# A change to a kernel

A Trainium2 kernel in Tile. Each change is traced through the code before it is run; then its result is given, and at the end why.

## The inputs

From the reference program:

~~~python
D_MODEL = 1024
BATCH = 1
SEQ = 512
DEPTH = 2
HEAD_DIM = 64
HEADS_A = 8
VDIM_A = 2 * HEAD_DIM
WIDTH_A = HEADS_A * VDIM_A
DILATED_GROUPS = ((128, 1), (512, 4), (2048, 16))
N_GROUPS_B = 3
HEADS_PER_GROUP_B = 4
HEADS_B = N_GROUPS_B * HEADS_PER_GROUP_B
WIDTH_B = HEADS_PER_GROUP_B * HEAD_DIM
D_FF = 4 * D_MODEL
ROPE_THETA = 500000.0
ROT_FRACTION = 4
Q_BLOCK = 128
EPS = 1e-6
NEG_INF = -1e30
Q_A_COLS = HEADS_A * 2 * HEAD_DIM
K_A_COLS = HEADS_A * 2 * HEAD_DIM
V_A_COLS = HEADS_A * VDIM_A
QKV_B_COLS = HEADS_B * HEAD_DIM
GATE_COLS = 2 * D_MODEL
IN_COLS = Q_A_COLS + K_A_COLS + V_A_COLS + 3 * QKV_B_COLS + GATE_COLS
IN_SPLITS = (
    Q_A_COLS,
    Q_A_COLS + K_A_COLS,
    Q_A_COLS + K_A_COLS + V_A_COLS,
    Q_A_COLS + K_A_COLS + V_A_COLS + QKV_B_COLS,
    Q_A_COLS + K_A_COLS + V_A_COLS + 2 * QKV_B_COLS,
    Q_A_COLS + K_A_COLS + V_A_COLS + 3 * QKV_B_COLS,
)
kernel_name = "hybrid_diffattn_dilated_encoder"
def setup_inputs(seed: int = 0) -> dict:
    key = jax.random.key(seed)
    ks = jax.random.split(key, 20)
    D = D_MODEL
    nrm = lambda k, shape, s: jax.random.normal(k, shape, jnp.float32) * s
    x = nrm(ks[0], (BATCH, SEQ, D), 1.0)
    c = nrm(ks[1], (BATCH, D), 1.0)
    offsets = jax.random.randint(ks[2], (BATCH, 1), 0, 1024, dtype=jnp.int32)
    positions = (jnp.arange(SEQ, dtype=jnp.int32)[None, :] + offsets).astype(jnp.int32)
    return {
        "x": x,
        "c": c,
        "positions": positions,
        "ada_w": nrm(ks[3], (DEPTH, D, 6 * D), D ** -0.5),
        "ada_b": nrm(ks[4], (DEPTH, 6 * D), 0.02),
        "norm_mix_g": 1.0 + nrm(ks[5], (DEPTH, D), 0.02),
        "norm_mlp_g": 1.0 + nrm(ks[6], (DEPTH, D), 0.02),
        "w_in": nrm(ks[7], (DEPTH, D, IN_COLS), D ** -0.5),
        "qk_gain_a": 1.0 + nrm(ks[8], (DEPTH, 2, HEAD_DIM), 0.02),
        "lambda_a": nrm(ks[9], (DEPTH, 4, HEAD_DIM), 0.1),
        "subln_g_a": 1.0 + nrm(ks[10], (DEPTH, VDIM_A), 0.02),
        "qk_gain_b": 1.0 + nrm(ks[11], (DEPTH, 2, HEAD_DIM), 0.02),
        "w_branch_a": nrm(ks[12], (DEPTH, WIDTH_A, D), WIDTH_A ** -0.5),
        "w_branch_b": nrm(ks[13], (DEPTH, WIDTH_B, D), WIDTH_B ** -0.5),
        "gate_bias": nrm(ks[14], (DEPTH, GATE_COLS), 0.02),
        "w_out": nrm(ks[15], (DEPTH, D, D), D ** -0.5),
        "w_mlp_up": nrm(ks[16], (DEPTH, D, D_FF), D ** -0.5),
        "w_mlp_down": nrm(ks[17], (DEPTH, D_FF, D), D_FF ** -0.5),
    }
def setup_inputs(seed=0):
    import zlib
    import numpy as np
    out = dict(_drawn_inputs(seed))
    spreads = {}
    factors = {'norm_mix_g': 8.0,
     'norm_mlp_g': 2.74,
     'qk_gain_a': 8.0,
     'lambda_a': 8.0,
     'subln_g_a': 8.0,
     'qk_gain_b': 8.0,
     'gate_bias': 8.0}
    for name, (base, spread) in spreads.items():
        noise = np.random.default_rng([zlib.crc32(name.encode()), seed]).standard_normal(out[name].shape)
        drawn = base * np.exp(spread * noise) if base else spread * noise
        out[name] = __import__('jax').numpy.asarray(drawn.astype(out[name].dtype))
    for name, factor in factors.items():
        out[name] = (out[name] * factor).astype(out[name].dtype)
    return out
~~~

## The kernel

This version passes the check below.

~~~python
import math
from contextlib import ExitStack
import numpy as np
import concourse.bass as bass
import concourse.tile as tile
from concourse import mybir
from concourse._compat import with_exitstack
F32 = mybir.dt.float32
R32 = mybir.dt.float32r
BF = mybir.dt.bfloat16
I32 = mybir.dt.int32
AF = mybir.ActivationFunctionType
OP = mybir.AluOpType
AX = mybir.AxisListType
DEPTH = 2
D = 1024
NT = 4
KT = 8
HEADS = 8
NFF = 32
FCH = 4
EPS = 1e-6
NEG = -1e30
ROT = 16
THETA = 500000.0
NB_Q = 14
def _pi_parts():
    two_pi = 2.0 * math.pi
    c1 = round(two_pi * 2.0 ** 8) / 2.0 ** 8
    c2 = round((two_pi - c1) * 2.0 ** 19) / 2.0 ** 19
    c3 = two_pi - c1 - c2
    return c1, c2, c3
@with_exitstack
def trunk(ctx, tc, x, c, pos, ada_w, ada_b, g_mix, g_mlp, w_qkv, w_gate, gain_a, gain_b, lam_a,
          subln, w_ba, w_bb, gate_b, w_out, w_up, w_down, out):
    nc = tc.nc
    pool = lambda name, bufs=1, space=bass.MemoryType.SB: ctx.enter_context(
        tc.tile_pool(name=name, bufs=bufs, space=space))
    PS = bass.MemoryType.PSUM
    consts = pool("consts")
    smallp = pool("small", 24)
    bigp = pool("big", 24)
    rawp = pool("raw", 4)
    wp = pool("w", 5)
    halfp = pool("half", 10)
    pp = pool("p", 2)
    sp = pool("scr", 2)
    accp = pool("acc", 3, PS)
    ssp = pool("ss", 1, PS)
    tpp = pool("tp", 2, PS)
    pvp = pool("pv", 1, PS)
    dram = pool("dram", 1, bass.MemoryType.DRAM)
    def nosync(after, before):
        tc.add_manual_dep(after.ins, before.ins.name,
                          mybir.DependencyInfo(mybir.DependencyClass.NoSync,
                                               mybir.DependencyReason.DATA), reason="order")
    small = lambda shape, name: smallp.tile(shape, F32, name=name, tag="s")
    chain = {"on": False, "last": None}
    def pe(ins):
        if chain["on"] and chain["last"] is not None:
            nosync(ins, chain["last"])
        chain["last"] = ins
        return ins
    matmul = lambda *a, **k: pe(nc.tensor.matmul(*a, **k))
    transpose = lambda *a: pe(nc.tensor.transpose(*a))
    big = lambda shape, dt, name: bigp.tile(shape, dt, name=name, tag="big")
    acc = lambda: accp.tile([128, 512], F32, name="acc", tag="acc")
    tps = lambda: tpp.tile([128, 4, 128], F32, name="tp", tag="tp")
    cbc = consts.tile([128, D], F32, name="cbc")
    nc.sync.dma_start(cbc, bass.AP(tensor=c.tensor, offset=c.offset, ap=[[0, 128], [1, D]]))
    ii = sp.tile([128, 128], F32, name="ii", tag="sq")
    nc.gpsimd.iota(ii, pattern=[[-1, 128]], base=0, channel_multiplier=1,
                   allow_small_or_imprecise_dtypes=True)
    identr = consts.tile([128, 128], R32, name="identr")
    nc.vector.tensor_scalar(identr, ii, 0.0, None, op0=OP.is_equal)
    ident = identr.bitcast(F32)
    half_neg = consts.tile([128, 8], F32, name="half_neg")
    nc.vector.memset(half_neg, -0.5)
    xr = {}
    def load_x(t, src):
        xt = big([128, D], F32, "xt")
        nc.sync.dma_start(xt, src[t])
        return xt
    modT, nscale, nlam, sg, gb = {}, {}, {}, {}, {}
    for l in range(DEPTH):
        modT[l] = consts.tile([128, 48], F32, name=f"modT{l}")
    silu_i = [nc.scalar.activation(cbc, cbc, AF.Silu)]
    adab = {}
    for l in range(DEPTH):
        adab[l] = consts.tile([128, 48], F32, name=f"adab{l}")
        nc.sync.dma_start(adab[l], ada_b[l])
    def ada(l, j):
        raw = rawp.tile([128, D], F32, name="raw", tag="raw")
        nc.sync.dma_start(raw, ada_w[l, j])
        nc.vector.tensor_tensor_reduce(raw, raw, cbc, 1.0, adab[l][:, j:j + 1], OP.mult, OP.add,
                                       modT[l][:, j:j + 1])
    gnorm = {}
    for l in range(DEPTH):
        for m, src in ((0, g_mix), (1, g_mlp)):
            gnorm[l, m] = consts.tile([128, KT], F32, name=f"gn{l}{m}")
            nc.sync.dma_start(gnorm[l, m], src[l])
    post = consts.tile([128, NT], I32, name="post")
    nc.sync.dma_start(post, pos)
    lamt, gaint = {}, {}
    for l in range(DEPTH):
        lamt[l] = sp.tile([128, 4, 64], F32, name="lamt", tag="y")
        nc.sync.dma_start(lamt[l], bass.AP(tensor=lam_a.tensor, offset=lam_a.offset + l * 256,
                                           ap=[[0, 128], [1, 256]]))
        gaint[l] = consts.tile([128, 2, 2, 64], F32, name=f"gain{l}")
        for i, g in enumerate((gain_a, gain_b)):
            nc.sync.dma_start(gaint[l][:, i], bass.AP(tensor=g.tensor, offset=g.offset + l * 128,
                                                      ap=[[0, 128], [1, 128]]))
        sg[l] = consts.tile([128, 1], F32, name=f"sg{l}")
        nc.sync.dma_start(sg[l], subln[l])
        gb[l] = consts.tile([128, 16], F32, name=f"gb{l}")
        nc.sync.dma_start(gb[l], gate_b[l])
    lam_init = {l: 0.8 - 0.6 * math.exp(-0.3 * l) for l in range(DEPTH)}
    for l in range(DEPTH):
        d2 = small([128, 2], "d2")
        lj = sp.tile([128, 2, 64], F32, name="lj", tag="sq")
        lv = lamt[l].rearrange("p (a b) d -> p a b d", b=2)
        nc.vector.tensor_mul(lj, lv[:, :, 0], lv[:, :, 1])
        nc.vector.reduce_sum(d2, lj, axis=AX.X)
        e2 = small([128, 2], "e2")
        silu_i.append(nc.scalar.activation(e2, d2, AF.Exp))
        nlam[l] = consts.tile([128, 1], F32, name=f"nlam{l}")
        nc.vector.tensor_sub(nlam[l], e2[:, 1:2], e2[:, 0:1])
        nc.vector.tensor_scalar(nlam[l], nlam[l], -lam_init[l], None, op0=OP.add)
        nc.vector.tensor_scalar(sg[l], sg[l], 1.0 - lam_init[l], None, op0=OP.mult)
    posf = consts.tile([128, NT], F32, name="posf")
    nc.vector.tensor_copy(posf, post)
    inv_freq = (THETA ** (-np.arange(0, ROT, 2) / ROT)).astype(np.float32)
    ang = consts.tile([128, NT, 8], F32, name="ang")
    for i in range(8):
        nc.vector.tensor_scalar(ang[:, :, i], posf, float(inv_freq[i]), None, op0=OP.mult)
    magic = 1.5 * 2.0 ** 23
    kk = consts.tile([128, NT, 8], F32, name="kk")
    ka = consts.tile([128, NT, 8], F32, name="ka")
    kb = consts.tile([128, NT, 8], F32, name="kb")
    nc.vector.tensor_scalar(kk, ang, 1.0 / (2.0 * math.pi), magic, op0=OP.mult, op1=OP.add)
    nc.vector.tensor_scalar(kk, kk, -magic, None, op0=OP.add)
    nc.vector.tensor_scalar(ka, kk, 1.0 / 2048.0, magic, op0=OP.mult, op1=OP.add)
    nc.vector.tensor_scalar(ka, ka, -magic, 2048.0, op0=OP.add, op1=OP.mult)
    nc.vector.tensor_sub(kb, kk, ka)
    for cp in _pi_parts():
        for kx in (ka, kb):
            nc.vector.scalar_tensor_tensor(ang, kx, -float(cp), ang, op0=OP.mult, op1=OP.add)
    lim = 3.1415925
    nc.vector.tensor_scalar(ang, ang, lim, -lim, op0=OP.min, op1=OP.max)
    sn = consts.tile([128, NT, 8], F32, name="sn")
    cs = consts.tile([128, NT, 8], F32, name="cs")
    silu_i.append(nc.scalar.activation(sn, ang, AF.Sin))
    nc.vector.scalar_tensor_tensor(kk, ang, -1.0, ang, op0=OP.mult, op1=OP.min)
    nc.vector.tensor_scalar(kk, kk, math.pi / 2.0, None, op0=OP.add)
    silu_i.append(nc.scalar.activation(cs, kk, AF.Sin))
    nsn = consts.tile([128, NT, 8], F32, name="nsn")
    nc.vector.tensor_scalar(nsn, sn, -1.0, None, op0=OP.mult)
    GT = consts.tile([128, NT, 4, 64], F32, name="GT")
    ST = consts.tile([128, NT, 2, 4, 16], F32, name="ST")
    def tables(l):
        g = gaint[l]
        nc.gpsimd.tensor_scalar(g[:, :, 0], g[:, :, 0], 0.125, None, op0=OP.mult)
        g4 = g.rearrange("p a b d -> p (a b) d")
        nc.gpsimd.tensor_copy(GT, g4[:, None].to_broadcast([128, NT, 4, 64]))
        for hf in range(2):
            nc.gpsimd.tensor_mul(
                GT[:, :, :, 8 * hf:8 * hf + 8],
                g4[:, None, :, 8 * hf:8 * hf + 8].to_broadcast([128, NT, 4, 8]),
                cs[:, :, None].to_broadcast([128, NT, 4, 8]))
            for ab in range(2):
                for qk in range(2):
                    nc.gpsimd.tensor_mul(
                        ST[:, :, ab, 2 * qk:2 * qk + 2, 8 * hf:8 * hf + 8],
                        g[:, ab, qk, 8 - 8 * hf:16 - 8 * hf][:, None, None].to_broadcast([128, NT, 2, 8]),
                        (nsn, sn)[hf][:, :, None].to_broadcast([128, NT, 2, 8]))
    mask0 = consts.tile([128, 7, 128], BF, name="mask0")
    mask12 = consts.tile([128, 2, 128], BF, name="mask12")
    def masks():
        ii = sp.tile([128, 128], F32, name="ii", tag="sq")
        nc.gpsimd.iota(ii, pattern=[[-1, 128]], base=0, channel_multiplier=1,
                       allow_small_or_imprecise_dtypes=True)
        mf = pp.tile([128, 7, 128], F32, name="mf", tag="p")
        nc.gpsimd.iota(mf, pattern=[[-1, 7], [-4, 128]], base=3, channel_multiplier=4,
                       allow_small_or_imprecise_dtypes=True)
        nc.vector.scalar_tensor_tensor(mf, mf, -1.0, mf, op0=OP.mult, op1=OP.max)
        nc.vector.tensor_scalar(mask0, mf, 64.0, NEG, op0=OP.is_gt, op1=OP.mult)
        nc.vector.scalar_tensor_tensor(mf[:, 0], ii, -1.0, ii, op0=OP.mult, op1=OP.max)
        nc.vector.tensor_scalar(mask12[:, 0], mf[:, 0], 64.0, NEG, op0=OP.is_gt, op1=OP.mult)
        nc.vector.tensor_scalar(mf[:, 1], ii, 0.25, magic, op0=OP.mult, op1=OP.add)
        nc.vector.tensor_scalar(mf[:, 1], mf[:, 1], -magic, -4.0, op0=OP.add, op1=OP.mult)
        nc.vector.tensor_add(mf[:, 1], mf[:, 1], ii)
        nc.vector.tensor_scalar(mf[:, 1], mf[:, 1], 0.0, -1.0, op0=OP.is_equal, op1=OP.add)
        nc.vector.tensor_scalar(mask12[:, 1], mf[:, 1], -NEG, None, op0=OP.mult)
    def split_w(src, n=1024, scale=None):
        raw = rawp.tile([128, 1024], F32, name="raw", tag="raw")
        nc.sync.dma_start(raw[:, :n], src)
        hi = wp.tile([128, 1024], R32, name="wh", tag="wh")
        lo = wp.tile([128, 1024], R32, name="wl", tag="wl")
        if scale is None:
            nc.scalar.activation(hi[:, :n], raw[:, :n], AF.Copy)
            nc.vector.tensor_sub(lo[:, :n], raw[:, :n], hi[:, :n].bitcast(F32))
        else:
            nc.scalar.activation(hi[:, :n], raw[:, :n], AF.Copy, scale=scale)
            nc.vector.scalar_tensor_tensor(lo[:, :n], raw[:, :n], scale, hi[:, :n].bitcast(F32),
                                           op0=OP.mult, op1=OP.subtract)
        return hi, lo
    def mm3(o, sh, sl, mh, ml, start, stop):
        matmul(o, sh, mh, start=start, stop=False)
        matmul(o, sh, ml, start=False, stop=False)
        matmul(o, sl, mh, start=False, stop=stop)
    def rsq(o, a, n):
        nc.gpsimd.tensor_scalar(a, a, EPS, None, op0=OP.add)
        nc.gpsimd.tensor_tensor(o, a, half_neg[:, :n], op=OP.pow)
    def norm(l, m, t, xt, aT, hT):
        n = pp.tile([128, D], F32, name="n", tag="p")
        ms = small([128, 1], "ms")
        rs = small([128, 1], "rs")
        nc.scalar.activation(n, xt, AF.Square, scale=1.0 / 32.0, accum_out=ms)
        rsq(rs, ms, 1)
        nc.scalar.activation(n, xt, AF.Copy, scale=rs)
        bT = modT[l][:, 24 * m:24 * m + 8]
        for q in range(2):
            tp = tps()
            for k in range(4):
                transpose(tp[:, k], n[:, (4 * q + k) * 128:(4 * q + k + 1) * 128], ident)
            h32 = sp.tile([128, 4, 128], F32, name="h32", tag="f512", bufs=6)
            for k in range(4):
                kt = 4 * q + k
                cols = slice(128 * t, 128 * t + 128)
                nc.vector.tensor_scalar(h32[:, k], tp[:, k], aT[:, kt:kt + 1], bT[:, kt:kt + 1],
                                        op0=OP.mult, op1=OP.add)
                nc.scalar.activation(hT[kt][:, 0, cols], h32[:, k], AF.Copy)
                nc.vector.tensor_sub(hT[kt][:, 1, cols], h32[:, k], hT[kt][:, 0, cols].bitcast(F32))
    def affine(l, m):
        aT = small([128, KT], "aT")
        sc = modT[l][:, 24 * m + 8:24 * m + 16]
        nc.vector.scalar_tensor_tensor(aT, sc, 1.0, gnorm[l, m], op0=OP.add, op1=OP.mult)
        return aT
    def grow(l, m):
        g = pp.tile([128, D], F32, name="grow", tag="p")
        for q in range(2):
            tp = tps()
            for k in range(4):
                j = 24 * m + 16 + 4 * q + k
                transpose(tp[:, k], modT[l][:, j:j + 1].to_broadcast([128, 128]), ident)
            nc.scalar.activation(g[:, 512 * q:512 * q + 512], tp.rearrange("p a b -> p (a b)"), AF.Copy)
        return g
    def qkv(l, p, ab, hT):
        w, kv = [], []
        def load(i):
            w.append(split_w(w_qkv[l, p, i], 768))
        def begin():
            kv.extend([big([128, 2, 512], R32, "q2"), big([128, 2, 512], R32, "k2"),
                       halfp.tile([128, 512], R32, name="kl", tag="half"),
                       halfp.tile([128, NT, 128], F32, name="v", tag="half")])
        def slot(t):
            st = {}
            tk = slice(128 * t, 128 * t + 128)
            def part(k0, k1):
                if k0 == 0:
                    if t == 0:
                        begin()
                    st["ps"] = acc()
                for kt in range(k0, k1):
                    wh, wl = w[kt // 2]
                    cw = slice(384 * (kt % 2), 384 * (kt % 2) + 384)
                    mm3(st["ps"][:, :384], hT[kt][:, 0, tk], hT[kt][:, 1, tk], wh[:, cw], wl[:, cw],
                        kt == 0, kt == KT - 1)
                if k1 == KT:
                    st["T"] = after(st["ps"])
            def after(ps):
                v = kv[3]
                ps4 = ps[:, :256].rearrange("p (a d) -> p a d", d=64)
                sq = sp.tile([128, 4, 64], F32, name="sq", tag="sq")
                nc.scalar.activation(sq, ps4, AF.Square, scale=0.125)
                ms = small([128, 4], "ms4")
                rs = small([128, 4], "rs4")
                nc.vector.reduce_sum(ms, sq, axis=AX.X)
                rsq(rs, ms, 4)
                y = sp.tile([128, 4, 64], F32, name="y", tag="y")
                g = GT[:, t, 2 * ab:2 * ab + 2][:, :, None].to_broadcast([128, 2, 2, 64])
                nc.vector.tensor_mul(y.rearrange("p (a b) d -> p a b d", b=2),
                                     ps4.rearrange("p (a b) d -> p a b d", b=2), g)
                sw = sp.tile([128, 4, 2, 8], F32, name="sw")
                nc.vector.tensor_mul(sw, ps4[:, :, :16].rearrange("p a (h d) -> p a h d", h=2)[:, :, ::-1],
                                     ST[:, t, ab].rearrange("p a (h d) -> p a h d", h=2))
                nc.scalar.activation(v[:, t], ps[:, 256:384], AF.Copy)
                nc.gpsimd.tensor_add(y[:, :, :16], y[:, :, :16], sw.rearrange("p a h d -> p a (h d)"))
                nc.vector.tensor_mul(y, y, rs[:, :, None].to_broadcast([128, 4, 64]))
                T = sp.tile([128, 10, 64], R32, name="T", tag="T", bufs=3)
                nc.scalar.activation(T[:, 0:4:3], y[:, 0:2], AF.Copy)
                nc.scalar.activation(T[:, 4:8].rearrange("p (a b) d -> p a b d", b=2),
                                     y[:, 2:4, None].to_broadcast([128, 2, 2, 64]), AF.Copy)
                nc.vector.tensor_sub(T[:, 1:3], y[:, 0:2], T[:, 0:4:3].bitcast(F32))
                nc.vector.tensor_sub(T[:, 8:10], y[:, 2:4], T[:, 4:8:2].bitcast(F32))
                return T.rearrange("p a d -> p (a d)")
            def turn():
                q2, k2, kl, _ = kv
                tp = tps()
                for i in range(4):
                    transpose(tp[:, i].bitcast(R32), st["T"][:, 128 * i:128 * i + 128], identr)
                nc.scalar.activation(q2[:, :, tk], tp[:, 0:2], AF.Copy)
                nc.scalar.activation(k2[:, :, tk], tp[:, 2:4], AF.Copy)
                tp = tps()
                transpose(tp[:, 0].bitcast(R32), st["T"][:, 512:640], identr)
                nc.vector.tensor_copy(kl[:, tk], tp[:, 0])
            return {"parts": [lambda: part(0, 3), lambda: part(3, 6), lambda: part(6, 8)], "turn": turn}
        return {"kv": kv, "load": load, "slots": [slot(t) for t in range(NT)]}
    last_exp = [None]
    def scores(o, c, qt, kv, ks):
        q2, k2, kl, _ = kv
        matmul(o, q2[:, c, qt], k2[:, c, ks], start=True, stop=False)
        r = slice(64 * c, 64 * c + 64)
        matmul(o, q2[r, c, qt], kl[r, ks], start=False, stop=True)
    def to_T(src, dst):
        tp = tps()
        for t in range(NT):
            transpose(tp[:, t], src[:, t], ident)
        tpf = tp.rearrange("p a b -> p (a b)")
        nc.scalar.activation(dst[:, 0], tpf, AF.Copy)
        nc.vector.tensor_sub(dst[:, 1], tpf, dst[:, 0].bitcast(F32))
    def att_a(l, kv, oaT):
        st = {}
        def begin():
            st["pv"] = pvp.tile([128, NT, 128], F32, name="pv", tag="pv")
            st["r0"] = small([128, NT], "r0")
        def tile_(t):
            u = {}
            qt = slice(128 * t, 128 * t + 128)
            def score():
                s = ssp.tile([128, 2, 512], F32, name="s", tag="s")
                for cc in range(2):
                    scores(s[:, cc], cc, qt, kv, slice(0, 512))
                nm = small([128, 2], "nm")
                nc.vector.reduce_max(nm, s, axis=AX.X, negate=True)
                p = u["p"] = pp.tile([128, 2, 512], F32, name="p", tag="p")
                sm = small([128, 2], "sm")
                for cc in range(2):
                    last_exp[0] = nc.scalar.activation(p[:, cc], s[:, cc], AF.Exp, bias=nm[:, cc:cc + 1],
                                                       accum_out=sm[:, cc:cc + 1])
                r2 = small([128, 2], "r2")
                nc.vector.reciprocal(r2, sm)
                rho = small([128, 1], "rho")
                nc.vector.scalar_tensor_tensor(rho, sm[:, 0:1], nlam[l], r2[:, 1:2], op0=OP.mult,
                                               op1=OP.mult)
                if t == 0:
                    begin()
                nc.gpsimd.tensor_copy(st["r0"][:, t:t + 1], r2[:, 0:1])
                nc.vector.scalar_tensor_tensor(p[:, 0], p[:, 1], rho, p[:, 0], op0=OP.mult, op1=OP.add)
            def turn():
                tp = tps()
                for k in range(4):
                    transpose(tp[:, k], u["p"][:, 0, 128 * k:128 * k + 128], ident)
                u["wT"] = sp.tile([128, 4, 128], F32, name="wT", tag="f512", bufs=6)
                nc.scalar.activation(u["wT"], tp, AF.Copy)
            def value():
                for k in range(4):
                    matmul(st["pv"][:, t], u["wT"][:, k], kv[3][:, k], start=k == 0, stop=k == 3)
                if t == NT - 1:
                    after()
            return [score, turn, value] + ([lambda: to_T(st["o"], oaT)] if t == NT - 1 else [])
        def after():
            pv, r0 = st["pv"], st["r0"]
            so = small([128, NT], "so")
            o = st["o"] = sp.tile([128, NT, 128], F32, name="o", tag="f512", bufs=6)
            for t in range(NT):
                nc.scalar.activation(o[:, t], pv[:, t], AF.Square, scale=r0[:, t:t + 1],
                                     accum_out=so[:, t:t + 1])
            nc.gpsimd.tensor_scalar(so, so, 1.0 / 128.0, EPS, op0=OP.mult, op1=OP.add)
            f = small([128, NT], "f")
            nc.gpsimd.tensor_tensor(f, so, half_neg[:, :NT], op=OP.pow)
            nc.gpsimd.tensor_mul(f, f, r0)
            nc.vector.tensor_mul(o, pv, f[:, :, None].to_broadcast([128, NT, 128]))
        return [tile_(t) for t in range(NT)]
    def att_b(kvs, obT):
        st = {}
        def begin():
            st["pv"] = pvp.tile([128, NT, 2, 64], F32, name="pvb", tag="pv")
            st["sum"] = small([128, NT, 2], "sall")
        def tile_(t, hd):
            u = {}
            qt = slice(128 * t, 128 * t + 128)
            hc = slice(64 * hd, 64 * hd + 64)
            def score():
                if t == 0 and hd == 0:
                    begin()
                s = ssp.tile([128, 2, 512], F32, name="s", tag="s")
                scores(s[:, 0], hd, qt, kvs[0], slice(0, 512))
                for g in (1, 2):
                    scores(s[:, 1, 128 * g - 128:128 * g], hd, qt, kvs[g], qt)
                e = u["e"] = pp.tile([128, 6, 128], F32, name="e", tag="p")
                n1 = small([128, 1], "n1")
                n2 = small([128, 1], "n2")
                nc.vector.tensor_tensor_reduce(
                    e[:, 0:4].rearrange("p a b -> p (a b)"), s[:, 0],
                    mask0[:, 3 - t:7 - t].rearrange("p a b -> p (a b)"),
                    -1.0, 1e38, OP.add, OP.min, n1)
                nc.vector.tensor_tensor_reduce(
                    e[:, 4:6].rearrange("p a b -> p (a b)"), s[:, 1, 0:256],
                    mask12.rearrange("p a b -> p (a b)"), -1.0, n1, OP.add, OP.min, n2)
                last_exp[0] = nc.scalar.activation(e, e, AF.Exp, bias=n2, scale=-1.0,
                                                   accum_out=st["sum"][:, t, hd:hd + 1])
            def turn():
                u["wT"] = []
                for a, n in ((0, 4), (4, 2)):
                    tp = tps()
                    for k in range(n):
                        transpose(tp[:, k], u["e"][:, a + k], ident)
                    wt = sp.tile([128, 4, 128], F32, name="wT", tag="f512", bufs=6)
                    nc.scalar.activation(wt[:, :n], tp[:, :n], AF.Copy)
                    u["wT"].append(wt)
            def value():
                pv = st["pv"]
                for k in range(4):
                    matmul(pv[:, t, hd], u["wT"][0][:, k], kvs[0][3][:, k, hc], start=k == 0, stop=False)
                for g in (1, 2):
                    matmul(pv[:, t, hd], u["wT"][1][:, g - 1], kvs[g][3][:, t, hc],
                           start=False, stop=g == 2)
                if t == NT - 1 and hd == 1:
                    after()
            return [score, turn, value] + ([lambda: to_T(st["o"], obT)] if t == NT - 1 and hd == 1 else [])
        def after():
            rb = small([128, NT, 2], "rb")
            nc.vector.reciprocal(rb, st["sum"])
            o = st["o"] = sp.tile([128, NT, 128], F32, name="ob", tag="f512", bufs=6)
            nc.vector.tensor_mul(o.rearrange("p t (a d) -> p t a d", a=2), st["pv"],
                                 rb[:, :, :, None].to_broadcast([128, NT, 2, 64]))
        return [tile_(t, hd) for t in range(NT) for hd in range(2)]
    def proj_T(w, kts, srcT, o=None):
        ps = acc() if o is None else o
        for i, kt in enumerate(kts):
            wh, wl, c0 = w[i]
            cw = slice(c0, c0 + 128)
            mm3(ps, wh[:, cw], wl[:, cw], srcT[kt][:, 0], srcT[kt][:, 1], i == 0, i == len(kts) - 1)
        return ps
    NRAW = 3
    LAG = 2
    AHEAD = 4
    for i in range(16):
        ada(0, (i % 2) * 8 + i // 2)
    tables(0)
    masks()
    for l in range(DEPTH):
        aT = affine(l, 0)
        hT = [big([128, 2, 512], R32, "hT") for _ in range(KT)]
        for t in range(NT):
            if l == 0:
                xr[t] = load_x(t, x)
            norm(l, 0, t, xr[t], aT, hT)
        if l == 0:
            xsrc = x
        else:
            xsrc = x2d
        oaT = [big([128, 2, 512], R32, "oaT") for _ in range(HEADS)]
        obT = [big([128, 2, 512], R32, "obT") for _ in range(2)]
        pieces = [qkv(l, p, int(p < 6), hT) for p in range(NB_Q)]
        gates = {}
        def gate_slot(j, i):
            st = {}
            def part(k0, k1):
                if k0 == 0:
                    if i == 0:
                        gates[j] = [halfp.tile([128, 512], F32, name="gate", tag="half") for _ in range(2)]
                    st["w"] = split_w(w_gate[l, 8 * i + j])
                    st["ps"] = acc()
                wh, wl = st["w"]
                for kt in range(k0, k1):
                    cw = slice(128 * kt, 128 * kt + 128)
                    mm3(st["ps"], wh[:, cw], wl[:, cw], hT[kt][:, 0], hT[kt][:, 1], kt == 0, kt == KT - 1)
                if k1 == KT:
                    src = st["ps"]
                    if j < NRAW:
                        nc.scalar.activation(gates[j][i], src, AF.Copy)
                        src = gates[j][i]
                    st["src"] = src
                    if j >= NRAW:
                        sigmoid()
            def sigmoid():
                ins = nc.scalar.activation(gates[j][i], st["src"], AF.Sigmoid,
                                           bias=gb[l][:, 8 * i + j:8 * i + j + 1])
                nosync(ins, last_exp[0])
            return {"parts": [lambda: part(0, 3), lambda: part(3, 6), lambda: part(6, 8)],
                    "sigmoid": sigmoid}
        slots = []
        for p in range(NB_Q):
            slots += pieces[p]["slots"]
        gslots = [gate_slot(j, i) for j in range(NRAW) for i in range(2)]
        slots += gslots
        due = {}
        tiles = []
        for hf in range(2):
            kvs = [pieces[3 * hf + g]["kv"] for g in range(3)]
            for k, tl in enumerate(att_b(kvs, obT[hf])):
                tiles.append((12 + LAG + 12 * hf + k // 2, k % 2, tl))
        for h in range(HEADS):
            for k, tl in enumerate(att_a(l, pieces[6 + h]["kv"], oaT[h])):
                tiles.append((28 + LAG + 4 * h + k, 0, tl))
        for at, side, tl in tiles:
            for d, stage in enumerate(tl):
                due.setdefault((at + (0, 1, 1, 3)[d], side, ("score", "turn", "value", "out")[d]),
                               []).append(stage)
        chain["on"] = True
        for i in range(4):
            pieces[0]["load"](i)
        def load(k, at):
            p = (k + 3) // 4
            if at == 3:
                p = k // 4
            i = {(1, 0): 0, (3, 1): 1, (3, 2): 2, (0, 3): 3}.get((k % 4, at))
            if i is not None and 0 < p < NB_Q:
                pieces[p]["load"](i)
        for k in range(max(len(slots), max(x[0] for x in due) + 1)):
            run = lambda side, *names: [f() for n in names for f in due.get((k, side, n), [])]
            parts = slots[k]["parts"] if k < len(slots) else [lambda: None] * 3
            load(k, 0)
            load(k, 3)
            parts[0]()
            run(0, "turn", "score")
            load(k, 1)
            parts[1]()
            load(k, 2)
            run(0, "value")
            run(1, "turn", "score")
            if LAG <= k < 4 * NB_Q + LAG:
                slots[k - LAG]["turn"]()
            parts[2]()
            run(1, "value")
            run(0, "out")
            run(1, "out")
        chain["on"] = False
        for g in gslots:
            g["sigmoid"]()
        x1 = {}
        zT = []
        wb = None
        for j in range(KT):
            for jj in range(NRAW if j == 0 else j + AHEAD, min(j + 1 + AHEAD, KT)):
                for i in range(2):
                    for f in gate_slot(jj, i)["parts"]:
                        f()
            if l == 0:
                for i in range(4):
                    ada(0, 16 + 4 * j + i)
            gt = gates[j]
            wh, wl = split_w(w_ba[l, j], scale=sg[l])
            psa = proj_T([(wh, wl, 128 * k) for k in range(KT)], range(KT), oaT)
            if j % 4 == 0:
                wb = split_w(w_bb[l, j // 4])
            psb = proj_T([(wb[0], wb[1], 256 * (j % 4) + 128 * k) for k in range(2)], range(2), obT)
            za = sp.tile([128, 512], F32, name="za", tag="f512", bufs=6)
            zb = sp.tile([128, 512], F32, name="zb", tag="f512", bufs=6)
            nc.vector.tensor_mul(za, psa, gt[0])
            nc.vector.tensor_mul(zb, psb, gt[1])
            nc.gpsimd.tensor_add(za, za, zb)
            z = big([128, 2, 512], R32, "zT")
            nc.scalar.activation(z[:, 0], za, AF.Copy)
            nc.vector.tensor_sub(z[:, 1], za, z[:, 0].bitcast(F32))
            zT.append(z)
        if l + 1 < DEPTH:
            tables(l + 1)
        gm = grow(l, 0)
        for cc in range(2):
            w = [split_w(w_out[l, cc, i]) for i in range(4)]
            cs_ = slice(512 * cc, 512 * cc + 512)
            for t in range(NT):
                if cc == 0:
                    x1[t] = load_x(t, xsrc)
                ps = acc()
                tk = slice(128 * t, 128 * t + 128)
                for kt in range(KT):
                    wh, wl = w[kt // 2]
                    cw = slice(512 * (kt % 2), 512 * (kt % 2) + 512)
                    mm3(ps, zT[kt][:, 0, tk], zT[kt][:, 1, tk], wh[:, cw], wl[:, cw], kt == 0, kt == KT - 1)
                d = sp.tile([128, 512], F32, name="d", tag="f512", bufs=6)
                nc.vector.tensor_mul(d, ps, gm[:, cs_])
                nc.vector.tensor_add(x1[t][:, cs_], x1[t][:, cs_], d)
        aT = affine(l, 1)
        hT = [big([128, 2, 512], R32, "hF") for _ in range(KT)]
        for t in range(NT):
            norm(l, 1, t, x1[t], aT, hT)
        gf = grow(l, 1)
        if l + 1 < DEPTH:
            x2d = dram.tile([NT, 128, D], F32, name=f"x2d{l}")
        for fc in range(NFF // FCH):
            uT = []
            for f in range(FCH):
                j = fc * FCH + f
                wh, wl = split_w(w_up[l, j])
                ps = acc()
                halves = 2 if j < 3 else 1
                for hv in range(halves):
                    wd = 512 // halves
                    hs = slice(hv * wd, hv * wd + wd)
                    for kt in range(KT):
                        kc = slice(128 * kt, 128 * kt + 128)
                        mm3(ps[:, hs], wh[:, kc], wl[:, kc], hT[kt][:, 0, hs], hT[kt][:, 1, hs],
                            kt == 0, kt == KT - 1)
                r = sp.tile([128, 512], F32, name="r", tag="f512", bufs=6)
                q = sp.tile([128, 512], F32, name="q", tag="f512", bufs=6)
                u = big([128, 2, 512], R32, "uT")
                nc.scalar.activation(r, ps, AF.Relu)
                nc.vector.scalar_tensor_tensor(q, ps, 0.0, r, op0=OP.max, op1=OP.mult)
                nc.scalar.activation(u[:, 0], q, AF.Copy)
                nc.vector.tensor_sub(u[:, 1], q, u[:, 0].bitcast(F32))
                uT.append(u)
            for cc in range(2):
                w = [split_w(w_down[l, fc, cc, i]) for i in range(2)]
                cs_ = slice(512 * cc, 512 * cc + 512)
                for t in range(NT):
                    ps = acc()
                    tk = slice(128 * t, 128 * t + 128)
                    for f in range(FCH):
                        wh, wl = w[f // 2]
                        cw = slice(512 * (f % 2), 512 * (f % 2) + 512)
                        mm3(ps, uT[f][:, 0, tk], uT[f][:, 1, tk], wh[:, cw], wl[:, cw], f == 0, f == FCH - 1)
                    d = sp.tile([128, 512], F32, name="d", tag="f512", bufs=6)
                    nc.vector.tensor_mul(d, ps, gf[:, cs_])
                    last = fc == NFF // FCH - 1
                    (nc.vector if last else nc.gpsimd).tensor_add(x1[t][:, cs_], x1[t][:, cs_], d)
                    if last and l == DEPTH - 1:
                        nc.sync.dma_start(out[t, :, cs_], x1[t][:, cs_])
            if l + 1 < DEPTH:
                for i in range(6):
                    ada(l + 1, fc * 6 + i)
        if l + 1 < DEPTH:
            for t in range(NT):
                nc.sync.dma_start(x2d[t], x1[t])
                xr[t] = x1[t]
_ORDER = ["x", "c", "pos", "ada_w", "ada_b", "g_mix", "g_mlp", "w_qkv", "w_gate", "gain_a", "gain_b",
          "lam_a", "subln", "w_ba", "w_bb", "gate_b", "w_out", "w_up", "w_down"]
def _layout(i):
    C = np.ascontiguousarray
    a = {}
    a["x"] = C(np.asarray(i["x"])[0].reshape(128, NT, D).transpose(1, 0, 2))
    a["c"] = C(i["c"])
    a["pos"] = C(np.asarray(i["positions"])[0].reshape(128, NT))
    a["ada_w"] = C(np.asarray(i["ada_w"]).transpose(0, 2, 1)).reshape(DEPTH, 48, 128, D)
    a["ada_b"] = C(np.asarray(i["ada_b"]).reshape(DEPTH, 48, 128).transpose(0, 2, 1))
    a["g_mix"] = C(np.asarray(i["norm_mix_g"]).reshape(DEPTH, KT, 128).transpose(0, 2, 1))
    a["g_mlp"] = C(np.asarray(i["norm_mlp_g"]).reshape(DEPTH, KT, 128).transpose(0, 2, 1))
    w = np.asarray(i["w_in"]).reshape(DEPTH, 4, 2, 128, -1)
    starts = [[o + 256 * g + 128 * hf for o in (3072, 3840, 4608)] for hf in range(2) for g in range(3)]
    starts += [[o + 128 * h for o in (0, 1024, 2048)] for h in range(HEADS)]
    pieces = []
    for st in starts:
        pc = np.concatenate([w[..., s:s + 128] for s in st], axis=-1)
        pieces.append(pc.transpose(0, 1, 3, 2, 4).reshape(DEPTH, 4, 128, 768))
    a["w_qkv"] = C(np.stack(pieces, axis=1))
    def stationary(m):
        dd, k, n = m.shape
        return C(m.reshape(dd, k // 128, 128, n // 128, 128).transpose(0, 3, 2, 1, 4)).reshape(
            dd, n // 128, 128, k)
    def moving(m):
        dd, k, n = m.shape
        return C(m.reshape(dd, k // 256, 2, 128, n // 512, 512).transpose(0, 4, 1, 3, 2, 5)).reshape(
            dd, n // 512, k // 256, 128, 1024)
    a["w_gate"] = stationary(np.asarray(i["w_in"])[:, :, 5376:])
    a["w_ba"] = stationary(np.asarray(i["w_branch_a"]))
    a["w_bb"] = C(stationary(np.asarray(i["w_branch_b"])).reshape(DEPTH, 2, 4, 128, 256)
                  .transpose(0, 1, 3, 2, 4)).reshape(DEPTH, 2, 128, 1024)
    a["w_out"] = moving(np.asarray(i["w_out"]))
    a["w_up"] = stationary(np.asarray(i["w_mlp_up"]))
    wd = moving(np.asarray(i["w_mlp_down"]))
    nf = NFF // FCH
    a["w_down"] = C(wd.reshape(DEPTH, 2, nf, FCH // 2, 128, 1024).transpose(0, 2, 1, 3, 4, 5))
    a["gain_a"] = C(i["qk_gain_a"])
    a["gain_b"] = C(i["qk_gain_b"])
    a["lam_a"] = C(i["lambda_a"])
    a["subln"] = C(np.asarray(i["subln_g_a"]).reshape(DEPTH, 128, 1))
    a["gate_b"] = C(np.asarray(i["gate_bias"]).reshape(DEPTH, 16, 128).transpose(0, 2, 1))
    return a
def kernel(**inputs):
    import concourse.bacc as bacc
    from concourse.bass_utils import run_bass_kernel_spmd
    a = _layout(inputs)
    nc = bacc.Bacc("TRN2", target_bir_lowering=False, num_devices=1, dynamic_dma_scratch_size=1024)
    arrays, args = {}, []
    for name in _ORDER:
        arrays[f"in_{name}"] = a[name]
        args.append(nc.dram_tensor(f"in_{name}", a[name].shape, mybir.dt.from_np(a[name].dtype),
                                   kind="ExternalInput").ap())
    args.append(nc.dram_tensor("out_x", (NT, 128, D), F32, kind="ExternalOutput").ap())
    with tile.TileContext(nc) as tc:
        trunk(tc, *args)
    r = run_bass_kernel_spmd(nc, [arrays], core_ids=[0])
    y = np.asarray(r.results[0]["out_x"])
    return np.ascontiguousarray(y.transpose(1, 0, 2)).reshape(1, 512, D)
~~~

## The check

Each version is built for the chip and then run in the instruction-level simulator with its race detector on. The run must end, and the outputs must be finite and agree with the reference within bounds. A version can fail by a data race, a semaphore race, a deadlock, NaN or inf, wrong values, a read of memory that it has not written, or a refusal by the build. The simulator fills memory that was never written with NaN and refuses most reads of bytes that still belong to an earlier tile. Tile gives a tile its slot at its first write; tiles of one tag take their slots in the order in which the code first writes them, while other ready work may be reordered; a deadlock over slots is found when the kernel is built. The race detector takes semaphore waits and drains, with what follows from them, as order. Queue order serves between TensorE's matmuls and transposes, except in the row-tile case below; on another engine it does not order a compute instruction's write after an earlier compute instruction's read, whatever the distance. It also counts as data races, when nothing orders them, two engines on one PSUM bank and 32-partition quadrant, reads included; two matmuls from different row tiles of one tiling mode into one bank and quadrant; and two Pool instructions in which different Q7 cores both read or both write the same 16 partitions, the cores being counted from each operand's start partition. A wait on an engine's compute instruction covers its earlier compute instructions. Most reads of SBUF or PSUM bytes last written under another tensor's name are refused, padding included.

## Change 1, to the kernel above

~~~diff
--- before.py
+++ after.py
@@ -497,7 +497,7 @@
                 tiles.append((28 + LAG + 4 * h + k, 0, tl))
         for at, side, tl in tiles:
             for d, stage in enumerate(tl):
-                due.setdefault((at + (0, 1, 1, 3)[d], side, ("score", "turn", "value", "out")[d]),
+                due.setdefault((at + (0, 2, 2, 4)[d], side, ("score", "turn", "value", "out")[d]),
                                []).append(stage)
         chain["on"] = True
         for i in range(4):
~~~

### Trace

1. The diff has one hunk, in the loop filling `due`. Stage offsets `(0, 1, 1, 3)` become `(0, 2, 2, 4)`: score stays at its slot, turn and value move one slot later, and out moves from +3 to +4. No tile, shape or operand changes. Lifetimes stretch for tag "p" (`pp`, 2 buffers), tag "half" (the v tiles), tag "pv" (1 buffer) and `o`. Tag "s" (`ssp`, 1 buffer) keeps its place.

2. Slot numbers. `tiles.append((12 + LAG + 12 * hf + k // 2, k % 2, tl))` with LAG = 2 puts the eight att_b tiles of hf = 0 at slots 14, 14, 15, 15, 16, 16, 17, 17, on sides 0 and 1. For hf = 1 the slots are 26 to 29. att_a uses `28 + LAG + 4 * h + k`, that is 30 to 61, side 0 only. The last out is at 61 + 4 = 65, and the loop runs to `max(x[0] for x in due) + 1`, so no stage is lost. That closes.

3. Does pv still hand over correctly? For hf = 1 the last value falls at slot 31 and `after()` follows. att_a head 0 calls begin at slot 30, but its pv is first written by value at 32. For head h the last value is at 35 + 4h; head h+1 first writes at 36 + 4h. The single pv buffer is written in the right order, because a slot is taken at first write.

4. Do the v tiles in "half" (10 buffers) still fit? Piece 13's v is read until slot 63 and piece 12's until 59. Gates add two tiles at each of slots 56, 58 and 60, six in all. At 56, pieces 12 and 13 hold 4 and the first gates 2; even with all six gates the count is 10. That closes.

5. Tag "p" in att_a: at slot k, `run(0, "turn", "score")` first transposes tile k−2's p, then scores tile k. Tiles k−2 and k−1 are live on entry; the turn frees k−2 before the new p is written. Two buffers are just enough.

6. Tag "p" in att_b, with two tiles per slot. In slot 14, side 0 scores and writes `e = u["e"] = pp.tile([128, 6, 128], F32, name="e", tag="p")`, then side 1 does the same. Call them e0 and e1. Before them come the norm and mask tiles of this tag, whose readers are all earlier in the code, so e0 and e1 take both buffers. Their last readers are `transpose(tp[:, k], u["e"][:, a + k], ident)`, now due at slot 16. Before the change they were due at 15, where each side's turn precedes its score.

7. Slot 15 now: side 0 has no turn due, because 14 + 2 = 16. Its score writes s by matmul (s is free once e1's two DVE reads of it finish), then `nc.vector.tensor_tensor_reduce(e[:, 0:4]...` must first-write e2. Both "p" buffers belong to e0 and e1, so e2 waits for e0's transposes of slot 16.

8. Question: can PE run slot 16's transposes ahead, so that e0 is released? `pe` adds `nosync(ins, chain["last"])` while `chain["on"] = True`, set before this loop. Every PE instruction is therefore placed after the previous one in code order. Between slot 15's side-0 score and slot 16's turn stands slot 15's side-1 score, whose first matmul writes another s.

9. `ssp = pool("ss", 1, PS)` gives s one buffer. Side 1's s needs side 0's s released. That release needs both reductions reading `s[:, 0]` and `s[:, 1, 0:256]`, which are the writes of e2. The cycle is: e2's write waits for e0's transposes; these follow, by chain, side 1's score matmuls; those wait for the s slot; that slot waits for e2's write. Nothing else releases e0 or s. The Trainium skill describes VectorE's queue as strict FIFO, and other DVE work cannot break this cycle anyway.

10. Remaining places: `last_exp[0]` is still the last recorded exp when sigmoids are traced, and `to_T(st["o"], ...)` still follows `after()` by two slots. Neither matters before slot 15.

11. Weighing: the only fault is the slot cycle on "p" and "s" at slot 15 of layer 0. It involves no timing choice, since four e tiles would have to be live where two fit, and chain order forbids early transposes. The forecast is that slot allocation gets stuck while the kernel is built and a deadlock is reported before any value is computed.

Verdict before the run: it deadlocks (chance of passing: 3 in 100).

### Result

The version deadlocked.

~~~text
DeadlockException: Deadlock detected!
Tile e_1420 (needed by I-1423, InstCustomDveAnt from kernel.py::394) is waiting for a slot of tag 'p' of pool 'p' (bufs=2); all of that tag's slots are held by e_1340, e_1362.
Tile s_1447 (needed by I-1448, InstMatmult from kernel.py::64) is waiting for a slot of tag 's' (without tag= or offset=, a tile's tag is its name) of pool 'ss' (bufs=1); all of that tag's slots are held by s_1413.
Tile wh_1623 (needed by I-1625, InstActivation from kernel.py::200) is waiting for a slot of tag 'wh' (without tag= or offset=, a tile's tag is its name) of pool 'w' (bufs=5); all of that tag's slots are held by wh_1199, wh_1263, wh_1428, wh_1443, wh_1497.
Tile raw_2003 (needed by I-2004, InstDMACopy from kernel.py::196) is waiting for a slot of tag 'raw' (without tag= or offset=, a tile's tag is its name) of pool 'raw' (bufs=4); all of that tag's slots are held by raw_1621, raw_1855, raw_1870, raw_1939.
If the tiles on a line above must be live at the same time, raise bufs= for their tag or give some of them another tag.
  line 683, in kernel: with tile.TileContext(nc) as tc:
~~~

## Trying a fix

Step 9 names this cycle: e_1340 and e_1362 hold both slots of tag 'p', e_1420 waits on them, and s_1447 waits behind s_1413. The wh and raw lines follow from the stalled PE. Four e tiles need room; SBUF is almost full, but tag "big" has idle slots here.

~~~diff
--- before.py
+++ after.py
@@ -389,5 +389,5 @@
                 for g in (1, 2):
                     scores(s[:, 1, 128 * g - 128:128 * g], hd, qt, kvs[g], qt)
-                e = u["e"] = pp.tile([128, 6, 128], F32, name="e", tag="p")
+                e = u["e"] = big([128, 6, 128], F32, "e")
                 n1 = small([128, 1], "n1")
                 n2 = small([128, 1], "n2")
~~~

Four e tiles fit in tag "big". At slot 17 it holds 8 hT, 8 q2/k2 and 4 e, 20 of 24; for hf = 1, obT[0] makes 21. No SBUF is added, and each e (3072 bytes) fits a 4096-byte slot. Tag "p" then serves att_a with two live tiles. Tag "half" peaks at 9 of 10 in att_b. A miscounted lifetime is the remaining risk, and a small one. Chance of passing: 91 in 100.

The patched version passed the check.

The pass confirms that four `e` tiles at distance 2 fit in tag "big" beside hT and q2/k2, and the patched version was not run on a chip. The patch cures the fault: change 1 stays whole, for att_b too. It gives up spare "big" slots. Undoing the new distance for att_b alone would be another place to mend. That the `wh` and `raw` lines merely follow from the stalled PE is inferred.

## Why change 1 failed

The deciding rule, which the message states, is that a tile waits until a slot of its tag is free. With two tiles scored per slot, a distance of 2 keeps four `e` tiles live against two buffers.

Before the change, `run(0, "turn", "score")` and `run(1, "turn", "score")` each transposed an `e` of the slot before, ahead of writing the next, so two buffers sufficed.

On a chip. The build stops while the instructions are being ordered, so no program exists and nothing reaches a chip.

The trace in hindsight. Steps 7 to 9 decided it, and the message matches them. Step 1 is wrong on two tiles, though the verdict does not rest on them: pv is first written by a `value` stage and last read in the `after()` that follows the last one, and `o` runs from that `after()` to "out", so both ends move by one slot and these lifetimes shift without stretching.

The pass of the patched version bears out step 5: att_a at distance 2 fits in two "p" buffers. It also bears out step 3 and the conclusion of step 4, since every stage keeps the offsets of the change. Step 4 is wrong on the gates: a tile takes its slot at its first write, which for `gates[j][i]` is the Copy at the end of its own slot, so they add one tile at each of slots 56 to 61, not two at 56, 58 and 60. Its limit of 10 still holds. pv and "half" hold for att_b at distance 2 as well, which the failing build, stopped at slot 15, could not show.

To carry over. When a software-pipelined stage is moved later, and in each slot the releasing stage still comes ahead of writing the next tile, as `turn` before `score` here, count for each kind of tile how many are written per slot times the new distance, and compare the sum over the kinds that are live together in one tag with its `bufs`. Then check whether a forced engine order and a single-buffer tag stop the releasing instructions from running early.
